# A change to a kernel

A Trainium2 kernel in raw Bass. Each change is traced through the code before it is run; then its result is given, and at the end why.

## The inputs

From the reference program:

~~~python
D_MODEL = 1024
BATCH = 1
SEQ = 512
DEPTH = 1
DEC_BATCH = 1
DEC_SEQ = 64
PAST_LEN = 256
CHUNK = 64
Q_BLOCK = 128
MLA_HEADS = 4
QK_NOPE = 128
QK_ROPE = 64
V_HEAD = 128
Q_LORA = 768
KV_LORA = 256
ROPE_BASE = 10000.0
GMLP_HEADS = 4
GMLP_HEAD_DIM = 128
GMLP_CHUNK = 128
MLA_WIDTH = MLA_HEADS * V_HEAD
GMLP_WIDTH = GMLP_HEADS * GMLP_HEAD_DIM
D_MIX = MLA_WIDTH + GMLP_WIDTH
D_IN = Q_LORA + KV_LORA + QK_ROPE + 2 * GMLP_WIDTH
PEER_HEADS = 8
N_KEYS = 128
N_EXPERTS = N_KEYS * N_KEYS
PEER_TOPK = 16
D_KEY = 256
PEER_BLOCK = 128
DEEPNORM_ALPHA = (2 * DEPTH) ** 0.25
DEEPNORM_BETA = (8 * DEPTH) ** -0.25
EPS = 1e-6
NEG = -1e30
kernel_name = 'hymba_mla_gmlp_peer_deepnorm_stream_step'
_drawn_inputs = setup_inputs
def setup_inputs(seed: int = 0) -> dict:
    key = jax.random.key(seed)
    ks = iter(jax.random.split(key, 40))
    def nrm(shape, s=1.0):
        return jax.random.normal(next(ks), shape, jnp.float32) * s
    L = DEPTH
    D = D_MODEL
    return {
        'x_prompt': nrm((BATCH, SEQ, D)),
        'x_sample': nrm((DEC_BATCH, DEC_SEQ, D)),
        'cache_ckv': nrm((L, DEC_BATCH, PAST_LEN, KV_LORA)),
        'cache_krope': nrm((L, DEC_BATCH, PAST_LEN, QK_ROPE)),
        'c_prompt': nrm((BATCH, D)),
        'c_sample': nrm((DEC_BATCH, D)),
        'ln_in_g': 1.0 + nrm((D,), 0.05),
        'ln_in_b': nrm((D,), 0.02),
        'w_ada': nrm((L, D, 6 * D), 0.2 * D ** -0.5),
        'b_ada': nrm((L, 6 * D), 0.01),
        'w_in': nrm((L, D, D_IN), D ** -0.5),
        'g_q': 1.0 + nrm((L, Q_LORA), 0.05),
        'g_kv': 1.0 + nrm((L, KV_LORA), 0.05),
        'w_uq': nrm((L, Q_LORA, MLA_HEADS * (QK_NOPE + QK_ROPE)), Q_LORA ** -0.5),
        'w_uk': nrm((L, KV_LORA, MLA_HEADS * QK_NOPE), KV_LORA ** -0.5),
        'w_uv': nrm((L, KV_LORA, MLA_HEADS * V_HEAD), DEEPNORM_BETA * KV_LORA ** -0.5),
        'g_v': 1.0 + nrm((L, GMLP_WIDTH), 0.05),
        'b_v': nrm((L, GMLP_WIDTH), 0.02),
        'w_s': nrm((L, GMLP_HEADS, GMLP_CHUNK, GMLP_CHUNK), 0.5 * GMLP_CHUNK ** -0.5),
        'b_s': 1.0 + nrm((L, GMLP_HEADS, GMLP_CHUNK), 0.01),
        'g_out_a': 1.0 + nrm((L, MLA_WIDTH), 0.05),
        'g_out_b': 1.0 + nrm((L, GMLP_WIDTH), 0.05),
        'w_o': nrm((L, D_MIX, D), DEEPNORM_BETA * D_MIX ** -0.5),
        'ln1_g': 1.0 + nrm((L, D), 0.05),
        'ln1_b': nrm((L, D), 0.02),
        'w_pq': nrm((L, D, PEER_HEADS * D_KEY), D ** -0.5),
        'sub_keys': nrm((L, PEER_HEADS, 2, N_KEYS, D_KEY // 2), (D_KEY // 2) ** -0.5),
        'peer_u': nrm((L, N_EXPERTS, D), D ** -0.5),
        'peer_v': nrm((L, N_EXPERTS, D), DEEPNORM_BETA),
        'ln2_g': 1.0 + nrm((L, D), 0.05),
        'ln2_b': nrm((L, D), 0.02),
    }
def setup_inputs(seed=0):
    import zlib
    import numpy as np
    out = dict(_drawn_inputs(seed))
    spreads = {}
    factors = {'b_v': 2.973, 'b_s': 3.676, 'ln2_b': 2.773}
    for name, (base, spread) in spreads.items():
        noise = np.random.default_rng([zlib.crc32(name.encode()), seed]).standard_normal(out[name].shape)
        drawn = base * np.exp(spread * noise) if base else spread * noise
        out[name] = __import__('jax').numpy.asarray(drawn.astype(out[name].dtype))
    for name, factor in factors.items():
        out[name] = (out[name] * factor).astype(out[name].dtype)
    return out
~~~

## The kernel

This version passes the check below. Parts that the changes do not touch are left out, as marked.

~~~python
from contextlib import ExitStack
import concourse.bass as bass
from concourse import mybir
F32 = mybir.dt.float32
F32R = mybir.dt.float32r
U32 = mybir.dt.uint32
ALU = mybir.AluOpType
ACT = mybir.ActivationFunctionType
AX = mybir.AxisListType
P = 128
D = 1024
KD = D // P
SEQ, DEC, PAST = 512, 64, 256
T = SEQ + DEC
# ... lines 15 to 17 left out
NT = len(TILES)
# ... lines 19 to 21 left out
HEADS, NOPE, ROPE, VH = 4, 128, 64, 128
QL, KVL = 768, 256
# ... lines 24 to 34 left out
Z_CKV, Z_KR, Z_GU, Z_GV, Z_N = QK, QK + CK, QK + CK + 1, QK + CK + 1 + GH, QK + CK + 1 + 2 * GH
# ... lines 36 to 38 left out
for _name, _n in VEC_LEN.items():
# ... lines 40 to 47 left out
PTILES = [(0, P), (P, P), (2 * P, P), (3 * P, CHUNK), (T - P, P)]
NPT = len(PTILES)
NDT = 3
ND = NDT * P
HALF, FULL = NDT, NDT + 1
# ... lines 53 to 55 left out
VAR_AT = {c: i + 1 for i, c in enumerate([("centre", FULL), ("var", FULL), ("centre", HALF), ("var", HALF), ("centre", 0), ("var", 0),
# ... lines 57 to 79 left out
CHOSEN = (FULL, HALF, 0, 1, 2)
assert early_by(ND // 4 - 1) == 2 * NGR
GB = 6
RING = 4
ORDER = dict(ada=2 * KD, w_in=Z_KR, w_in2=Z_N - Z_KR, w_uq=6, ada2=8, w_o=1, ada3=4, w_o2=1, ada4=4, w_o3=1, ada5=4,
# ... lines 85 to 97 stand in the diff
GATING_HIGH = (3, GROUP_AT, GROUP_AT + 4, GROUP_AT + 8)
SINGLE = 8
SH1, SC1, GT1, SH2, SC2, GT2 = (KD * i for i in range(6))
def wait(eng, sem, value):
    if not (isinstance(value, int) and value <= 0):
        eng.wait_ge(sem, value)
# ... lines 104 to 117 left out
    def __init__(self, at, i=None, by=0):
        self.at, self.i, self.by = at, i, by
    def __call__(self, times=1, plus=0):
        at = self.at * times + plus
# ... lines 122 to 127 left out
class Chain:
    def __init__(self, eng, sem):
        self.eng, self.sem, self.n = eng, sem, 0
    def __call__(self, ins):
        ins.then_inc(self.sem, 1)
        self.n += 1
        self.eng.wait_ge(self.sem, self.n)
def build(nc, a):
    with ExitStack() as ctx:
        def sem(name):
            return ctx.enter_context(nc.semaphore(name))
        base = 16512
        def at(name, shape, offset, dt=F32):
            return nc.alloc_sbuf_tensor_at(name, shape, dt, offset=base + offset)
        o = 0
        regions = {}
        for name, size in dict(consts=NCONST * 4, vecs=NVEC * 4, ones=512, mod=96 * 4, small=2048, x0=KD * T * 4,
                               hi=KD * T * 4, lo=KD * T * 4, wraw=RING * 4096, wsplit=4 * 4096,
# ... lines 146 to 151 left out
        R = regions
# ... lines 153 to 159 left out
        rstd = at("rstd", [P, NT], R["small"] + 192)
        std = at("std", [P, NT], R["small"] + 224)
        negmax = at("negmax", [P, 32], R["small"] + 256)
# ... lines 163 to 167 left out
        x1_gb = at("x1_gb", [P, 2 * KD], R["small"] + 896)
        fold = at("fold", [P, 2], R["small"] + 960)
        silu_pad = at("silu_pad", [P, KD, 32], R["small"] + 1024)
        x0T = at("x0T", [P, KD, T], R["x0"])
# ... lines 172 to 177 stand in the diff
        x_tok = at("x_tok", [P, NT, D], R["z"])
        val = at("val", [P, VT, HEADS * VH], R["z"])
        r_T = at("r_T", [P, KD, T], R["z"])
        h2T = at("h2T", [P, KD, T], R["z"] + KD * T * 4)
# ... lines 182 to 190 left out
        pq_hi = at("pq_hi", [P, D], R["p"], F32R)
        pq_lo = at("pq_lo", [P, D], R["p"] + 4096, F32R)
        v_tok = at("v_tok", [P, NT, GH * P], R["hi"])
        wsT = at("wsT_sb", [P, GH, P], R["hi"] + 10240)
        bs = at("bs_sb", [P, GH, P], R["hi"] + 12288)
# ... lines 196 to 199 left out
        B = R["z"]
        gt2_main = at("gt2_main", [P, KD, T], R["lo"])
# ... lines 202 to 231 left out
        top_f = at("top_f", [P, NPT, HP, TOPK], B + 94208)
        sel = at("sel", [P, ND], B + 99328)
        h2_half = at("h2_half", [P, D], B + 100864)
        gate_all = at("gate_all", [P, NGR // 2, 4, 3], B + 104960)
        one_i = at("one_i", [P, 4, 4, NK], R["wsplit"])
        one_j = at("one_j", [P, 4, 4, NK], R["wsplit"] + 8192)
        e_hi = at("e_hi", [P, 2, D // 2], B + 105728, F32R)
        e_lo = at("e_lo", [P, 2, D // 2], B + 109824, F32R)
        v_raw = at("v_raw", [P, 3, D], B)
        v_hi = at("v_hi", [P, 2, D], B + 12288, F32R)
        v_lo = at("v_lo", [P, 2, D], B + 20480, F32R)
        ga_hi = at("ga_hi", [P, GROUP, ND], B + 28672, F32R)
        ga_lo = at("ga_lo", [P, GROUP, ND], B + 34816, F32R)
        g_in = at("g_in", [P, 2, NG, GROUP, GS], B + 40960)
        gath = at("gath", [P, GB, D], B + 53248)
        f_full = at("f_full", [P, D], B + 89088)
        f_half = at("f_half", [P, D], B + 93184)
        a_early = at("a_early", [P, 2, ND], B + 97280)
        a_g = at("a_g", [P, 2, ND], B + 105728)
        ga32 = at("ga32", [P, 2, ND], B + 108800)
        act_v = at("act_v", [P, NGR // 2, PER], B + 111872)
        act_g = at("act_g", [P, NGR // 2, PER], B + 112640)
        idx12 = at("idx12", [P, 2, PER], B + 113920, U32)
        act12 = at("act12", [P, 2, PER], B + 114016)
# ... lines 256 to 262 stand in the diff
        perm = consts[:, C_PERM:C_PERM + P]
        cosT = consts[:, C_COS:C_COS + T]
        sinT = consts[:, C_SIN:C_SIN + T]
        iota = consts[:, C_IOTA:C_IOTA + NK]
# ... lines 267 to 273 stand in the diff
        names = """lo_odd silu adaused adaev adat var std xn xT x0e x0o mod h32 hhi hlo whi wlo wused evac sqz rowsA
            cqrow vsum vc2 vvarr vn cqn cqhi cqlo ckvn swap rot gsum gsumev kmm kev vmm vev vtt vte gmm bt sc
            mx ex pn pt pte pv pve rowsB rowr sqa sqb mhi mlo m mean1 rc1 sq1 var1 varr h2 h2hi h2lo smm h2t
# ... lines 277 to 283 stand in the diff
        s_v = [sem(f"v_landed{i}") for i in range(GROUP)]
        s_gi = [sem(f"gates_landed{i}") for i in range(2)]
        s_gw = [sem(f"gates_written{i}") for i in range(2)]
        s_e = [sem(f"early_landed{i}") for i in range(2)]
        s_eo = [sem(f"early_written{i}") for i in range(2)]
        s_er = [sem(f"early_read{i}") for i in range(2)]
# ... lines 290 to 292 left out
        END = {n: SPLIT_AT[n] + ORDER[n] for n in ORDER}
        N_LIN = END["w_pq2"]
        G_PQ = SPLIT_AT["w_pq"]
# ... lines 296 to 298 left out
        MIX = list(range(HEADS, KD)) + list(range(HEADS))
        LACED = range(FIRST["ada2"] // 4, FIRST["ada7"] // 4)
# ... lines 301 to 329 left out
        def _(sp):
            def stream(name, dram):
                width = WIDTH[name] * P
                g0 = RING_AT[name]
# ... lines 334 to 342 stand in the diff
                in_steps(sp, ORDER[name], RING, load)
# ... lines 344 to 350 stand in the diff
                    if b + 2 < NGR:
                        sp.wait_ge(s["elo"], 2 * b + 2)
                        load_early(b + 2)
                    sp.wait_ge(s["eg"], b + 1)
                    sp.dma_start(early[b], e_out[:, b % 2]).then_inc(s_eo[b % 2], 16)
            def load_early(b):
                sp.dma_start(w_raw[:, 2 + b % 2], a["peer_uT"][GROUP * b + EARLY]).then_inc(s_e[b % 2], 16)
            def load_u(g, par, j):
                wait(sp, s["ulo"], g(EARLY, j + 1 - EARLY))
                sp.dma_start(w_raw[:, j], a["peer_uT"][g(GROUP, j)]).then_inc(s_u[j], 16)
            sp.wait_ge(s["wlo"], N_LIN)
# ... lines 362 to 366 left out
            def load_v(g, e):
                wait(sp, s["vlo"], g(GROUP, e + 1 - GROUP))
                src = a["peer_v"].rearrange("(b p) n -> b p n", p=P)[g(GROUP, e)]
                sp.dma_start(v_slot(e), src).then_inc(s_v[e], 16)
            def opening_weights(s0, s1):
                src = gates.rearrange("s j (b i) t -> b j s (i t)", i=GROUP)[0]
                sp.dma_start(g_in[:, 0, s0:s1].rearrange("p s i t -> p s (i t)"), src[:, s0:s1]).then_inc(s_gi[0], 16)
            def load_weights(g, par):
                wait(sp, s["ga"], g(GROUP, -GROUP))
                src = gates.rearrange("s j (b i) t -> b j s (i t)", i=GROUP)[g()]
                sp.dma_start(g_in[:, par].rearrange("p s i t -> p s (i t)"), src).then_inc(s_gi[par], 16)
                sp.dma_start(a_early[:, par], early[g()]).then_inc(s_er[par], 16)
            for i in range(2):
                sp.wait_ge(s_gw[i], 16 * len(range(i, OPEN, 2)))
            opening_weights(0, OPEN)
            sp.wait_ge(s["chose"], NPT)
            sp.wait_ge(s_eo[0], 16)
            sp.dma_start(a_early[:, 0], early[0]).then_inc(s_er[0], 16)
            sp.wait_ge(s["elo"], 2 * NGR)
            load_u(Step(0), 0, 2)
            for i in range(2):
                sp.wait_ge(s_gw[i], 16 * len(range(i, NG - 1, 2)))
# ... lines 389 to 393 left out
            sp.wait_ge(s_gw[1], 16 * len(range(1, NG, 2)))
            for i in range(2):
                sp.wait_ge(s_eo[i], 16 * len(range(i, NGR, 2)))
            sp.wait_ge(s["sele"], NDT)
            def sp_step(g, par, half, edge=None):
# ... lines 399 to 407 left out
                load_weights(after, 1 - par)
                load_u(after, 1 - par, 2)
                for e in range(3):
# ... lines 411 to 424 stand in the diff
            sp.wait_ge(s["ft"], 1)
            store(1)
            sp.wait_ge(s["y"], 3)
# ... lines 428 to 434 stand in the diff
            def low_parts(name, b0=0, b1=None):
                kk = WIDTH[name]
                for b in range(b0, ORDER[name] if b1 is None else b1):
                    slot, g = (RING_AT[name] + b) % RING, (SPLIT_AT[name] + b) % 2
                    wait(pool, s["wlo"], SPLIT_AT[name] + b)
                    pool.wait_ge(s["whi"], SPLIT_AT[name] + b + 1)
                    nc.gpsimd.tensor_tensor(w_lo[:, g, 0:kk * P], w_raw[:, slot, 0:kk * P],
                                            w_hi[:, g, 0:kk * P].bitcast(F32), ALU.subtract).then_inc(s["wlo"], 1)
            def low_blocks(src, high, n):
                for k in range(1, n, 2):
                    pool.wait_ge(s[high], k + 1)
                    nc.gpsimd.tensor_tensor(act_lo[:, k], src[:, k], act_hi[:, k].bitcast(F32), ALU.subtract).then_inc(s["lo_odd"], 1)
# ... lines 447 to 457 stand in the diff
            low_parts("w_uq", 0, 1)
            low_blocks(tmp, "cqhi", QK)
            low_parts("w_uq", 1)
            pool.wait_ge(s["wused"], END["w_uq"])
            pool.dma_start(wsT[:], a["wsT"]).then_inc(s_gm, 16)
            pool.dma_start(bs[:], a["b_s"].partition_broadcast(P)).then_inc(s_gm, 16)
            pool.wait_ge(s["vte"], NT)
            pool.dma_start(a["new_v"], v_tok[0:DEC, SAMPLE, :]).then_inc(s["out"], 16)
            for t, (t0, n) in enumerate(TILES):
# ... lines 467 to 476 left out
            for name in GATING:
                low_parts(name)
            low_parts("w_o5", 0, 1)
# ... lines 480 to 487 left out
            pool.dma_start(skT[:], a["skT"]).then_inc(s_sk, 16)
            low_parts("w_pq2")
            pool.wait_ge(s_const, 32)
            def offsets(r):
                w = r % 4
                wait(pool, s["gmat"], r - 3)
# ... lines 494 to 518 left out
            for j in range(2):
                pool.wait_ge(s["uhi"], j + 1)
                nc.gpsimd.tensor_tensor(w_lo[:, j], w_raw[:, j], w_hi[:, j].bitcast(F32), ALU.subtract).then_inc(s["ulo"], 1)
# ... lines 522 to 531 left out
                    pool.wait_ge(s["gd"], g(PER, u - GB + 1))
                    if looped:
                        pool.sem_inc(s["group"], 1)
                    gather(table, par, u)
# ... lines 536 to 545 stand in the diff
        @block.tensor
        def _(pe):
            def mm(out, lhsT, rhs, start, stop):
                return nc.tensor.matmul(out, lhsT, rhs, start=start, stop=stop)
            def ada_strip(g, n, bank):
                if n == 0:
                    wait(pe, s["adaev"], g)
                part = max((k for k in FIRST if k.startswith("ada") and FIRST[k] <= 4 * g), key=FIRST.get)
# ... lines 554 to 562 stand in the diff
                for n in range(4 * q, 4 * q + 4):
                    ada_strip(g, n, bank)
            def ada_rows(g, bank=7):
                for q in range(2):
                    ada_quad(g, q, bank)
            def ada_columns(g, out):
                pe.wait_ge(s["adaev"], g + 1)
                for j in range(4):
                    ins = mm(out[:, 2 * j:2 * j + 2], cond[:, j * P:(j + 1) * P], fold[:], True, True)
                ins.then_inc(s["adat"], 1)
            pe.wait_ge(s["silu"], 2)
            def opening_ada(g):
                ada_rows(g)
                if g == 0:
# ... lines 577 to 587 stand in the diff
                for t, (t0, n) in enumerate(TILES):
                    out = ps[:, b0, t0:t0 + n] if t < SAMPLE else ps[:, b0 + 1, 0:DEC]
                    ins = nc.tensor.transpose(out, x_tok[0:n, t, k * P:(k + 1) * P], ident[0:n, 0:n])
                ins.then_inc(s["xT"], 1)
            opening_ada(3)
            def linear(name, ready, behind=None, at={}):
                kk, s0 = WIDTH[name], SPLIT_AT[name]
                def one(b, u):
# ... lines 596 to 600 left out
                    wait(pe, s["evac"], b + s0 - 1)
                    for half, (c0, c1) in enumerate(HALVES):
                        n = 0
                        for k in range(kk):
                            if first and half == 0 and ready == "h":
                                pe.wait_ge(s["hlo"], k + 1)
                            elif first and half == 0 and ready is not None:
                                if k % 2:
                                    pe.wait_ge(s["lo_odd"], ODD[ready] + k // 2 + 1)
                                else:
                                    pe.wait_ge(s[ready + "lo"], k // 2 + 1)
# ... lines 612 to 658 left out
            pe.wait_ge(s_cache, 32)
            pe.wait_ge(s_ukv, 32)
# ... lines 661 to 685 left out
            pe.wait_ge(s_gm, 32)
# ... lines 687 to 751 left out
            def gating_group(n, out, moved):
                tl = n // 4
                if n % 4 == 0:
                    pe.wait_ge(s["wlo"], SPLIT_AT["w_o"] + tl + 1)
                wait(pe, s["gsumev"], moved)
# ... lines 757 to 805 left out
            def sum_residual(b, u):
                pe.wait_ge(s["evac"], b + SPLIT_AT["w_o"] + 1)
# ... lines 808 to 817 left out
            for b in range(KD):
                tl = 4 + b // 2
                if b % 2 == 0:
                    pe.wait_ge(s["wlo"], SPLIT_AT["w_o"] + tl + 1)
                if b == 0:
                    pe.wait_ge(s["gsumev"], 16)
                wait(pe, s["evac"], SPLIT_AT["w_o"] + b - 1)
# ... lines 825 to 834 left out
            def opening_queries():
# ... lines 836 to 838 left out
                for k in range(KD):
                    pe.wait_ge(s["h2lo"], k + 1)
                    c = slice(k * P, (k + 1) * P)
                    for b in range(2):
                        g = G_PQ + b
                        hi, lo = (w_hi[:, g % 2, c], w_lo[:, g % 2, c]) if b else (pq_hi[:, c], pq_lo[:, c])
# ... lines 845 to 866 left out
            def sub_scores(b, u):
                if b == 0:
                    pe.wait_ge(s_sk, 16)
                    pe.wait_ge(s["mod"], 4)
                pe.wait_ge(s["evac"], b + G_PQ + 1)
                wait(pe, s["top1"], b - 1)
# ... lines 873 to 881 left out
            def transpose_choices(t):
                t0, n = PTILES[t]
                pe.wait_ge(s["chose"], CHOSEN.index(t) + 1)
                wait(pe, s["onehot"], (t - 1) * P // 4)
# ... lines 886 to 900 left out
            def early_products(n0, n1):
                for n in range(n0, n1):
# ... lines 903 to 905 left out
                    if h == 0:
                        wait(pe, s["eg"], b - 1)
# ... lines 908 to 919 left out
            for r in range(ND // 4):
# ... lines 921 to 923 left out
                wait(pe, s["gst"], r - 1)
# ... lines 925 to 942 left out
            def activations(g, par, j):
                w = (par + j) % 2
                pe.wait_ge(s["ulo"], g(EARLY, j + 1))
                wait(pe, s["ag"], g(EARLY, j - 1))
# ... lines 947 to 957 left out
            def pe_step(g, par, half, edge=None):
# ... lines 959 to 968 left out
                if edge == "tail":
                    pe.wait_ge(s["var2"], VAR_AT["centre", FULL])
# ... lines 971 to 973 left out
                if edge != "tail":
                    activations(g, par, 2)
                    if edge == "first":
                        pe.wait_ge(s["eg"], NGR)
                        pe.wait_ge(s["chose"], NPT)
# ... lines 979 to 986 left out
        def _(act):
            def f(out, in_, func=ACT.Copy, **kw):
                return nc.scalar.activation(out, in_, func, **kw)
            act.wait_ge(s_vec, 16)
            act.wait_ge(s["silu"], 1)
            f(silu_pad[:, :, 0:2], vecs[:, VEC_AT["c"]:VEC_AT["c"] + 16].rearrange("p (k c) -> p k c", c=2),
              ACT.Silu).then_inc(s["silu"], 1)
            def ada_copy(g, bank=7):
                act.wait_ge(s["adaused"], 4 * g + 4)
                wait(act, s["adat"], g)
                f(cond[:], ps[:, bank, :]).then_inc(s["adaev"], 1)
# ... lines 998 to 1000 left out
                f(x0T[:, k], ps[:, b0:b0 + 2, :].rearrange("p b n -> p (b n)")[:, 0:T], ACT.Identity,
                  bias=vec("ln_in_b", k), scale=vec("ln_in_g", k)).then_inc(s["x0o"], 1)
            f(rowsum[:, 31:32], silu_pad[:, 0, 2:3], ACT.Sqrt)
# ... lines 1004 to 1013 stand in the diff
            def first_high(name):
                s0, g0 = SPLIT_AT[name], RING_AT[name]
                act.wait_ge(s_w[g0 % RING], 16 * (g0 // RING + 1))
                wait(act, s["wused"], s0 - 1)
                f(w_hi[:, s0 % 2, 0:WIDTH[name] * P], w_raw[:, g0 % RING, 0:WIDTH[name] * P]).then_inc(s["whi"], 1)
# ... lines 1019 to 1029 left out
            first_high("w_in")
# ... lines 1031 to 1036 left out
            def linear(name, evacuate, at={}, then=None, done=1):
                kk, s0, g0 = WIDTH[name], SPLIT_AT[name], RING_AT[name]
# ... lines 1039 to 1041 left out
                def one(b, u):
                    slot = (g0 + u) % RING
                    if not (isinstance(b, int) and b < done):
                        act.wait_ge(s_w[slot], loads(b, u))
                        wait(act, s["wused"], b + s0 - 1)
                        f(w_hi[:, (s0 + u) % 2, 0:kk * P], w_raw[:, slot, 0:kk * P]).then_inc(s["whi"], 1)
# ... lines 1048 to 1051 left out
                def out(b, u):
# ... lines 1053 to 1055 left out
                    if evacuate is q_blk:
                        wait(act, s["smm"], b + (s0 - G_PQ - 1))
# ... lines 1058 to 1092 left out
            def token_deviations(n):
                act.wait_ge(s["rowr"], n)
                f(std[:], rstd[:], ACT.Sqrt).then_inc(s["std"], 1)
# ... lines 1096 to 1133 left out
            for i in range(GH, KD):
                mix_high(i)
                if i == GH + 1:
                    act.wait_ge(s_w[(RING_AT["w_o5"] + 1) % RING], 16 * ((RING_AT["w_o5"] + 1) // RING + 1))
                    act.wait_ge(s["wused"], SPLIT_AT["w_o5"])
                    f(w_hi[:, (SPLIT_AT["w_o5"] + 1) % 2], w_raw[:, (RING_AT["w_o5"] + 1) % RING]).then_inc(s["whi"], 1)
            linear("w_o5", None, done=2)
            act.wait_ge(s_w[RING_AT["w_pq"] % RING], 16 * (RING_AT["w_pq"] // RING + 1))
            f(pq_hi[:], w_raw[:, RING_AT["w_pq"] % RING]).then_inc(s["whi"], 1)
            act.wait_ge(s_w[(RING_AT["w_pq"] + 1) % RING], 16 * ((RING_AT["w_pq"] + 1) // RING + 1))
            act.wait_ge(s["wused"], G_PQ)
            f(w_hi[:, (G_PQ + 1) % 2], w_raw[:, (RING_AT["w_pq"] + 1) % RING]).then_inc(s["whi"], 1)
# ... lines 1146 to 1151 left out
            for k in range(KD):
# ... lines 1153 to 1158 left out
                if k == 5:
                    act.wait_ge(s_w[RING_AT["w_pq2"] % RING], 16 * (RING_AT["w_pq2"] // RING + 1))
                    act.wait_ge(s["wused"], G_PQ - 1)
                    f(w_hi[:, G_PQ % 2], w_raw[:, RING_AT["w_pq2"] % RING]).then_inc(s["whi"], 1)
# ... lines 1163 to 1182 left out
            def early_high(n):
# ... lines 1184 to 1186 left out
                wait(act, s["emm"], n - 1)
                f(e_hi[:, h], w_raw[:, 2 + b % 2, h * (D // 2):(h + 1) * (D // 2)]).then_inc(s["ehi"], 1)
            def early_activations(n0, n1):
                for n in range(n0, n1):
# ... lines 1191 to 1202 left out
                    if h == 1:
                        act.wait_ge(s["emm"], n + 1)
                        wait(act, s_eo[b % 2], 16 * (b // 2))
                        f(e_out[:, b % 2], ps[:, b % 2, 0:ND], ACT.Gelu_apprx_tanh).then_inc(s["eg"], 1)
            def u_high(g, par, j):
                w = (par + j) % 2
                act.wait_ge(s_u[j], g(16, 16))
                wait(act, s["amm"], g(EARLY, j - 1))
                f(w_hi[:, w], w_raw[:, j]).then_inc(s["uhi"], 1)
# ... lines 1212 to 1249 left out
            def v_high(g, e):
                act.wait_ge(s_v[e], g(16, 16))
                wait(act, s["fmm"], g(GROUP, e - 1))
                f(v_hi[:, e % 2], v_slot(e)).then_inc(s["vhi"], 1)
            def gelu(g, par, i):
                w = (par + i) % 2
                act.wait_ge(s["amm"], g(EARLY, i + 1))
                wait(act, s["ga"], g(GROUP, (-2, -1, 1)[i]))
                f(a_g[:, w], ps[:, 6 + w, 0:ND], ACT.Gelu_apprx_tanh).then_inc(s["ag"], 1)
            def weighted_high(g, e):
                act.wait_ge(s["ga"], g(GROUP, e + 1))
                wait(act, s["fmm"], g(GROUP, e + 1 - GROUP))
# ... lines 1262 to 1290 left out
            def centred_squares(t):
                i, n = LAST_ORDER.index(t), PTILES[t][1]
                act.wait_ge(s["var2"], VAR_AT["centre", t])
                f(y_sq[0:n], y_tok[0:n, t], ACT.Square, bias=negmax[0:n, i:i + 1],
                  accum_out=rowsum[0:n, i:i + 1]).then_inc(s["std2"], 1)
            def last_deviation(t):
                i, n = LAST_ORDER.index(t), PTILES[t][1]
                act.wait_ge(s["var2"], VAR_AT["var", t])
                f(std[0:n, i:i + 1], rstd[0:n, i:i + 1], ACT.Sqrt).then_inc(s["std2"], 1)
            def normalized(t):
                i, n = LAST_ORDER.index(t), PTILES[t][1]
                act.wait_ge(s["rstd2"], i + 1)
                f(y_tok[0:n, t], y_tok[0:n, t], ACT.Identity, bias=rinv[0:n, i:i + 1],
                  scale=rstd[0:n, i:i + 1]).then_inc(s["yn"], 1)
            for t in (FULL, HALF):
# ... lines 1306 to 1311 stand in the diff
            normalized(0)
            last_deviation(1)
            centred_squares(2)
            last_deviation(2)
        @block.vector
        def _(dve):
            v = nc.vector
            step = Chain(dve, s_dve)
            v.memset(silu_pad[:], 0.0).then_inc(s["silu"], 1)
            v.memset(ones[:], 1.0)
            step(v.memset(meanvar[:], 1.0))
            dve.wait_ge(s_const, 16)
            v.tensor_reduce(fold[:], ident.rearrange("p (q r) -> p r q", r=32)[:, 0:2, :], AX.X, ALU.add).then_inc(s["var"], 1)
            for t, (t0, n) in enumerate(TILES):
# ... lines 1326 to 1329 left out
            v.tensor_scalar(rstd[:], meanvar[:, :, 1], EPS, None, ALU.add).then_inc(s["var"], 1)
            dve.wait_ge(s["std"], 1)
            step(v.reciprocal(rstd[:], std[:]))
            for t, (t0, n) in enumerate(TILES):
                v.tensor_scalar(x_tok[0:n, t], x_tok[0:n, t], meanvar[0:n, t, 0:1], rstd[0:n, t:t + 1],
                                ALU.subtract, ALU.mult).then_inc(s["xn"], 1)
            dve.wait_ge(s_vec, 16)
            for k in range(0, KD, 2):
                dve.wait_ge(s["xT"], k + 1)
                b0 = 1 + 2 * (k % 3)
                v.tensor_scalar(x0T[:, k], ps[:, b0:b0 + 2, :].rearrange("p b n -> p (b n)")[:, 0:T], vec("ln_in_g", k),
                                vec("ln_in_b", k), ALU.mult, ALU.add).then_inc(s["x0e"], 1)
# ... lines 1342 to 1361 left out
            def input_low(k):
                dve.wait_ge(s["hhi"], k + 1)
                v.tensor_tensor(act_lo[:, k], tmp[:, k], act_hi[:, k].bitcast(F32), ALU.subtract).then_inc(s["hlo"], 1)
# ... lines 1365 to 1370 left out
            def linear(name, extra=None, done=1):
                kk, s0, g0 = WIDTH[name], SPLIT_AT[name], RING_AT[name]
                def one(b, u):
                    slot, g = (g0 + u) % RING, (s0 + u) % 2
                    if not (isinstance(b, int) and b < done):
                        wait(dve, s["wlo"], b + s0)
# ... lines 1377 to 1388 left out
            def low_rank_squares(b, u):
                dve.wait_ge(s["evac"], b + 1)
                if isinstance(b, int) and b == 0:
                    dve.wait_ge(s["hlo"], KD)
# ... lines 1393 to 1396 left out
            v.tensor_scalar(row(1), pair(6), 1.0 / KVL, EPS, ALU.mult, ALU.add).then_inc(s["cqrow"], 1)
# ... lines 1398 to 1422 left out
            v.tensor_scalar(row(3), pair(4), 1.0 / (GH * P), EPS, ALU.mult, ALU.add).then_inc(s["vvarr"], 1)
# ... lines 1424 to 1431 left out
            dve.wait_ge(s_const, 32)
# ... lines 1433 to 1437 left out
            v.tensor_tensor(krT[:, NEW:], rows[:, 0, SEQ:T], rows[:, 1, SEQ:T], ALU.add).then_inc(s["rot"], 1)
# ... lines 1439 to 1441 left out
            for j in range(2):
                step(v.tensor_tensor(row(2 + j), pair(4 + 2 * j), sinT.rearrange("p (s h) -> p s h", s=2), ALU.mult))
                step(v.tensor_tensor(rows[:, j], qT[:, HEADS + j], cosT, ALU.mult))
                v.tensor_tensor(qT[:, HEADS + j], rows[:, j], rows[:, 2 + j], ALU.add).then_inc(s["rot"], 1)
            dve.wait_ge(s_gm, 32)
# ... lines 1447 to 1456 left out
            v.tensor_tensor(z[:, Z_GV], z[:, Z_GV], z[:, Z_GV + 1], ALU.add).then_inc(s["sqb"], 1)
# ... lines 1458 to 1470 left out
            def gating_residual(n, bank):
                if n % 4 == 3:
                    dve.wait_ge(s["wused"], SPLIT_AT["w_o"] + n // 4 + 1)
                else:
                    dve.wait_ge(s["gsum"], n // 4 * 3 + n % 4 + 1)
                add_residual(x0T, n // 2, n % 2, bank, P).then_inc(s["gsumev"], 1)
            def token_scales(at, n):
# ... lines 1478 to 1482 left out
                v.tensor_scalar(rstd[:], sums, 1.0 / (HEADS * VH), EPS, ALU.mult, ALU.add).then_inc(s["rowr"], 1)
                dve.wait_ge(s["std"], 4 + n // 2)
                step(v.reciprocal(rstd[:], std[:]))
                v.tensor_tensor(spread[:].rearrange("p (t n) -> p t n", n=P), ident.unsqueeze(1).to_broadcast([P, NT, P]),
                                rstd[:].unsqueeze(2).to_broadcast([P, NT, P]), ALU.mult).then_inc(s["rowr"], 1)
# ... lines 1488 to 1497 left out
            for i, (h, t) in enumerate(units):
# ... lines 1499 to 1507 left out
                v.tensor_scalar(negmax[0:n, i:i + 1], rowmax[0:n, i:i + 1], -SCALE, None, ALU.mult).then_inc(s["mx"], 1)
# ... lines 1509 to 1570 left out
            v.tensor_scalar(row(1), pair(6), 1.0 / D, EPS, ALU.mult, ALU.add).then_inc(s["varr"], 1)
# ... lines 1572 to 1683 left out
            for q in range(NG):
                dve.wait_ge(s["selt"], q // PIECES + 1)
                def rows_of(g, k, w):
                    wait(dve, s["gmat"], g(1, -3))
# ... lines 1688 to 1697 left out
            def u_low(g, par, j):
                w = (par + j) % 2
                dve.wait_ge(s["uhi"], g(EARLY, j + 1))
                v.tensor_tensor(w_lo[:, w], w_raw[:, j], w_hi[:, w].bitcast(F32), ALU.subtract).then_inc(s["ulo"], 1)
            def weighted(g, par, e):
# ... lines 1703 to 1709 left out
                wait(dve, s["gahi"], g(GROUP, e - 1))
                wait(dve, s["galo"], g(GROUP, e - 1))
# ... lines 1712 to 1719 left out
            def slot_op(g, par, half, u):
# ... lines 1721 to 1725 left out
                else:
                    dve.wait_ge(s["gd"], g(PER, u))
                    w = act_g[:, g(1, -(NGR // 2)), u:u + 1]
                    v.scalar_tensor_tensor(f_rows[:], gath[:, u % GB], w, f_rows[:], ALU.mult, ALU.add).then_inc(s["gd"], 1)
# ... lines 1730 to 1784 left out
            def product(t, src):
                n = PTILES[t][1]
                v.tensor_tensor(y_tok[0:n, t].rearrange("p (k d) -> p k d", d=P), src.rearrange("p (k d) -> p k d", d=P),
# ... lines 1788 to 1792 left out
            def residual_sum(t):
# ... lines 1794 to 1797 left out
                step(v.tensor_tensor_reduce(y_tok[0:n, t], y_tok[0:n, t], rest, 1.0, 0.0, ALU.add, ALU.add, meanvar[0:n, i, 0:1]))
                v.tensor_scalar(negmax[0:n, i:i + 1], meanvar[0:n, i, 0:1], -1.0 / D, None, ALU.mult).then_inc(s["var2"], 1)
            def variance(t):
                i, n = LAST_ORDER.index(t), PTILES[t][1]
                dve.wait_ge(s["std2"], STD_AT["square", t])
                v.tensor_scalar(rstd[0:n, i:i + 1], rowsum[0:n, i:i + 1], 1.0 / D, EPS, ALU.mult, ALU.add).then_inc(s["var2"], 1)
            def reciprocal_std(t):
                i, n = LAST_ORDER.index(t), PTILES[t][1]
                dve.wait_ge(s["std2"], STD_AT["std", t])
                step(v.reciprocal(rstd[0:n, i:i + 1], std[0:n, i:i + 1]))
# ... lines 1808 to 1819 stand in the diff
            step(v.tensor_tensor(f_half[0:HB], f_half[0:HB], h2_half[0:HB], ALU.add))
            product(HALF, f_half[0:HB])
            variance(FULL)
            residual_sum(HALF)
# ... lines 1824 to 1827 left out
            variance(HALF)
            dense_product(1)
            reciprocal_std(HALF)
            shift(HALF)
            residual_sum(0)
            dense_product(2)
            variance(0)
            residual_sum(1)
            reciprocal_std(0)
# ... lines 1837 to 1843 stand in the diff
            variance(2)
            last_output(1)
            centred_gain(2)
            reciprocal_std(2)
            last_output(2)
_OUTS = dict(y_prompt=(1, SEQ, D), y_sample=(1, DEC, D), ckv_p=(1, 1, SEQ, KVL), kr_p=(1, 1, SEQ, ROPE),
             ckv_s=(1, 1, DEC, KVL), kr_s=(1, 1, DEC, ROPE), new_v=(1, 1, DEC, GH * P))
def layout(x):
# ... lines 1852 to 1858 left out
    w_in = x["w_in"][0]
    kr = w_in[:, QL + KVL:QL + KVL + ROPE]
    w_in = np.concatenate([w_in[:, :QL + KVL], kr, kr, w_in[:, QL + KVL + ROPE:]], axis=1)
# ... lines 1862 to 1877 left out
    out = dict(
# ... lines 1879 to 1882 left out
        ada=x["w_ada"][0].reshape(4, 2, P, 12, 512).transpose(3, 0, 2, 1, 4).reshape(48, P, D),
        w_in=blocked(w_in), w_uq=blocked(w_uq),
# ... lines 1885 to 1903 left out
~~~

## The check

Each version is built for the chip and then run in the instruction-level simulator with its race detector on. The run must end, and the outputs must be finite and agree with the reference within bounds. A version can fail by a data race, a semaphore race, a deadlock, NaN or inf, wrong values, a read of memory that it has not written, or a refusal by the build. The simulator fills memory that was never written with NaN and refuses most reads of bytes that still belong to an earlier tile.

## Change 1, to the kernel above

~~~diff
--- before.py
+++ after.py
@@ -85,13 +85,15 @@
              w_o4=1, ada6=4, w_o5=4, w_pq=2, ada7=KD, w_pq2=HP - 2)
 def stem(name):
     return name.rstrip("234567")
-RING_AT, SPLIT_AT, FIRST = {}, {}, {}
+ASIDE = (1, 2)
+RING_AT, RING_LEN, SPLIT_AT, FIRST = {}, {}, {}, {}
 _g = 0
 for _name, _n in ORDER.items():
     RING_AT[_name] = _g
+    RING_LEN[_name] = 2 * RING if _name == "ada" else _n
     SPLIT_AT[_name] = sum(ORDER[k] for k in SPLIT_AT if not k.startswith("ada"))
     FIRST[_name] = sum(ORDER[k] for k in FIRST if stem(k) == stem(_name))
-    _g += _n
+    _g += RING_LEN[_name]
 WIDTH = {k: QK if k == "w_uq" else KD for k in ORDER}
 GATING = ("w_o", "w_o2", "w_o3", "w_o4")
 GROUP_AT = 7
@@ -172,6 +174,7 @@
         act_hi = at("act_hi", [P, KD, T], R["hi"], F32R)
         act_lo = at("act_lo", [P, KD, T], R["lo"], F32R)
         w_raw = at("w_raw", [P, RING, D], R["wraw"])
+        ada_in = [at(f"ada_in{i}", [P, 4, D], R[where]) for i, where in enumerate(("lo", "hi"))]
         w_hi = at("w_hi", [P, 2, D], R["wsplit"], F32R)
         w_lo = at("w_lo", [P, 2, D], R["wsplit"] + 8192, F32R)
         z = at("z", [P, Z_N, T], R["z"])
@@ -256,7 +259,6 @@
         def v_slot(e):
             return v_raw[:, e] if e < 3 else w_raw[:, 3]
         y_tok = at("y_tok", [P, NPT, D], B + 53248)
-        y_mid = at("y_mid", [P, 2, D], B + 12288)
         y_sq = at("y_sq", [P, D], B + 40960)
         gb2 = at("gb2", [P, 2, D], B)
         ident = consts[:, C_ID:C_ID + P]
@@ -267,7 +269,7 @@
         def vec(name, k):
             return vecs[:, VEC_AT[name] + k:VEC_AT[name] + k + 1]
         ps = ctx.enter_context(nc.psum_tensor("ps", [P, 8, 512], F32))
-        s_const, s_vec, s_cache, s_ukv, s_gm, s_sk, s_gb = map(sem, "s_const s_vec s_cache s_ukv s_gm s_sk s_gb".split())
+        s_const, s_vec, s_cache, s_ukv, s_gm, s_sk, s_ada1_gb = map(sem, "s_const s_vec s_cache s_ukv s_gm s_sk s_ada1_gb".split())
         s_x = [sem(f"x_landed{i}") for i in range(NT)]
         s_w = [sem(f"w_landed{i}") for i in range(RING)]
         s_dve = sem("own_dve")
@@ -277,7 +279,9 @@
             h2te gd idx act wgt rowt rowte fsub fexp top1 chose selt sele offi onehot gmat gst ehi elo emm eg uhi ulo vhi
             vlo amm ag ga gahi galo fmm dots var2 std2 wsm ax group ft prod yt y yn yg rstd2 out otr ote""".split()
         s = {n: sem("s_" + n) for n in names}
-        s_y = sem("y_written")
+        s_ada2_y = sem("ada2_landed_then_y_written")
+        S_ADA = (s_ada1_gb, s_ada2_y)
+        ADA_LANDED = 4 * 16
         s_moved = sem("sums_moved")
         s_g = [sem(f"rows_landed{i}") for i in range(GB)]
         s_u = [sem(f"u_landed{i}") for i in range(EARLY)]
@@ -334,9 +338,9 @@
                 def load(b, u):
                     slot = (g0 + u) % RING
                     held = name if not isinstance(b, int) or b >= RING else \
-                        next((k for k in ORDER if 0 <= g0 + b - RING - RING_AT[k] < ORDER[k]), "ada")
+                        next((k for k in ORDER if 0 <= g0 + b - RING - RING_AT[k] < RING_LEN[k]), "ada")
                     if held.startswith("ada"):
-                        wait(sp, s["adaused"], b + (g0 - RING - RING_AT[held] + FIRST[held] + 1))
+                        wait(sp, s["adaused"], b + (g0 - RING - RING_AT[held] + FIRST[held] + 1 + 4 * len(ASIDE) * (held == "ada")))
                     else:
                         wait(sp, s["wlo"], b + (g0 - RING - RING_AT[held] + SPLIT_AT[held] + 1))
                     sp.dma_start(w_raw[:, slot, 0:width], dram[b]).then_inc(s_w[slot], 16)
@@ -344,7 +348,15 @@
             for t, (t0, n) in enumerate(TILES):
                 src = a["x_prompt"][t0:t0 + n] if t < SAMPLE else a["x_sample"]
                 sp.dma_start(x_tok[0:n, t], src).then_inc(s_x[t], 16)
-            for name in ORDER:
+            for g in range(ORDER["ada"] // 4):
+                for j in range(4):
+                    if g in ASIDE:
+                        sp.dma_start(ada_in[g - 1][:, j], a["ada"][4 * g + j]).then_inc(S_ADA[g - 1], 16)
+                    else:
+                        if g:
+                            sp.wait_ge(s["adaused"], j + 1)
+                        sp.dma_start(w_raw[:, j], a["ada"][4 * g + j]).then_inc(s_w[j], 16)
+            for name in list(ORDER)[1:]:
                 stream(name, a[stem(name)][FIRST[name]:])
             def early_blocks(b0, b1):
                 for b in range(b0, b1):
@@ -411,14 +423,14 @@
                     load_v(after, e)
             each_step(sp, sp_step)
             sp.wait_ge(s["vlo"], NB)
-            sp.dma_start(gb2[:, 0], a["ln2_g"].partition_broadcast(P)).then_inc(s_gb, 16)
-            sp.dma_start(gb2[:, 1], a["ln2_b"].partition_broadcast(P)).then_inc(s_gb, 16)
+            sp.dma_start(gb2[:, 0], a["ln2_g"].partition_broadcast(P)).then_inc(s_ada1_gb, 16)
+            sp.dma_start(gb2[:, 1], a["ln2_b"].partition_broadcast(P)).then_inc(s_ada1_gb, 16)
             def store(t):
                 t0, n = PTILES[t]
                 m = min(n, SEQ - t0)
-                sp.dma_start(a["y_prompt"][t0:t0 + m], y_tok[0:m, t]).then_inc(s_y, 16)
+                sp.dma_start(a["y_prompt"][t0:t0 + m], y_tok[0:m, t]).then_inc(s_ada2_y, 16)
                 if m < n:
-                    sp.dma_start(a["y_sample"], y_tok[m:n, t]).then_inc(s_y, 16)
+                    sp.dma_start(a["y_sample"], y_tok[m:n, t]).then_inc(s_ada2_y, 16)
             for i, t in enumerate((FULL, HALF)):
                 sp.wait_ge(s["y"], i + 1)
                 store(t)
@@ -428,7 +440,7 @@
             store(0)
             sp.wait_ge(s["ft"], 2)
             store(2)
-            sp.wait_ge(s_y, 16 * (NPT + 1))
+            sp.wait_ge(s_ada2_y, ADA_LANDED + 16 * (NPT + 1))
             sp.wait_ge(s["out"], 16 * (1 + 2 * NT))
         @block.gpsimd
         def _(pool):
@@ -447,11 +459,11 @@
             pool.dma_start(vecs[:], a["vecs"]).then_inc(s_vec, 16)
             pool.dma_start(consts[:, 0:C_COS], a["consts"][:, 0:C_COS]).then_inc(s_const, 16)
             pool.wait_ge(s_const, 16)
-            pool.wait_ge(s["adaused"], ORDER["ada"])
+            low_parts("w_in", 0, 1)
+            pool.wait_ge(s["hlo"], KD)
             pool.dma_start(consts[:, C_COS:], a["consts"][:, C_COS:]).then_inc(s_const, 16)
             pool.dma_start(ckvT[:, :, SEQ:NEW], a["cacheT"]).then_inc(s_cache, 16)
             pool.dma_start(krT[:, SEQ:NEW], a["krcacheT"]).then_inc(s_cache, 16)
-            low_parts("w_in", 0, 1)
             pool.dma_start(w_uk[:], a["w_uk"]).then_inc(s_ukv, 16)
             pool.dma_start(w_uv[:], a["w_uv"]).then_inc(s_ukv, 16)
             low_parts("w_in2")
@@ -536,10 +548,10 @@
             each_step(pool, pool_step)
             pool.wait_ge(s["gd"], PER * NGR)
             pool.dma_start(h2_half[0:HB], f_half[HB:P]).then_inc(s_moved, 16)
-            pool.wait_ge(s_gb, 32)
+            pool.wait_ge(s_ada1_gb, ADA_LANDED + 32)
             for i, t in enumerate(LAST_ORDER[:3]):
                 n = PTILES[t][1]
-                pool.wait_ge(s["yn"], i + 1)
+                pool.wait_ge(s["yn"], i + 1 + (t == 0))
                 nc.gpsimd.tensor_tensor(y_tok[0:n, t], y_tok[0:n, t], gb2[0:n, 0], ALU.mult).then_inc(s["yg"], 1)
                 pool.wait_ge(s["yg"], i + 1)
                 nc.gpsimd.tensor_tensor(y_tok[0:n, t], y_tok[0:n, t], gb2[0:n, 1], ALU.add).then_inc(s["y"], 1)
@@ -554,9 +566,15 @@
                 j, i = divmod(n, 2)
                 r = RING_AT[part] + 4 * g + j - FIRST[part]
                 strip = slice(32 * (n % 4), 32 * (n % 4) + 32)
-                if i == 0:
+                aside = g in ASIDE
+                if FIRST[part] == 0 and g > max(ASIDE):
+                    r -= 4 * len(ASIDE)
+                if aside and n == 0:
+                    pe.wait_ge(S_ADA[g - 1], ADA_LANDED)
+                if not aside and i == 0:
                     pe.wait_ge(s_w[r % RING], 16 * (r // RING + 1))
-                ins = mm(ps[strip, bank, :], silu_pad[:, n, :], w_raw[:, r % RING, i * 512:(i + 1) * 512], n < 4, n >= 4)
+                rows_in = ada_in[g - 1][:, j] if aside else w_raw[:, r % RING]
+                ins = mm(ps[strip, bank, :], silu_pad[:, n, :], rows_in[:, i * 512:(i + 1) * 512], n < 4, n >= 4)
                 if i == 1:
                     ins.then_inc(s["adaused"], 1)
             def ada_quad(g, q, bank=7):
@@ -577,11 +595,12 @@
                     pe.wait_ge(s["var"], 1)
                 ada_columns(g, ps[:, 0, 8 * g:8 * g + 8])
             opening_ada(0)
+            opening_ada(1)
             pe.wait_ge(s_const, 16)
             pe.wait_ge(s["xn"], NT)
             for k in range(KD):
-                if k in (2, 5):
-                    opening_ada(1 + k // 3)
+                if k == 3:
+                    opening_ada(2)
                 if k >= 3:
                     pe.wait_ge(s["x0o" if (k - 3) % 2 else "x0e"], (k - 3) // 2 + 1)
                 b0 = 1 + 2 * (k % 3)
@@ -1004,10 +1023,10 @@
             act.wait_ge(s["var"], 2)
             f(std[:], rstd[:], ACT.Sqrt).then_inc(s["std"], 1)
             ada_copy(0)
+            ada_copy(1)
             x0_block(1)
-            ada_copy(1)
+            ada_copy(2)
             x0_block(3)
-            ada_copy(2)
             x0_block(5)
             x0_block(7)
             ada_copy(3)
@@ -1306,6 +1325,9 @@
                 centred_squares(t)
                 last_deviation(t)
                 normalized(t)
+            act.wait_ge(s_ada1_gb, ADA_LANDED + 32)
+            act.wait_ge(s["var2"], VAR_AT["centre", HALF])
+            f(ps[:, 6:8, :].rearrange("p b n -> p (b n)"), gb2[:, 0]).then_inc(s["yn"], 1)
             centred_squares(0)
             last_deviation(0)
             centred_squares(1)
@@ -1808,12 +1830,15 @@
             def shift(t):
                 i, n = LAST_ORDER.index(t), PTILES[t][1]
                 v.tensor_tensor(rinv[0:n, i:i + 1], negmax[0:n, i:i + 1], rstd[0:n, i:i + 1], ALU.mult).then_inc(s["rstd2"], 1)
+            def middle(t):
+                return ps[:, 2 * t - 2:2 * t, :].rearrange("p b n -> p (b n)")
             def centred_gain(t):
                 i = LAST_ORDER.index(t)
-                step(v.scalar_tensor_tensor(y_mid[:, t - 1], y_tok[:, t], negmax[:, i:i + 1], gb2[:, 0], ALU.add, ALU.mult))
+                step(v.scalar_tensor_tensor(middle(t), y_tok[:, t], negmax[:, i:i + 1],
+                                            ps[:, 6:8, :].rearrange("p b n -> p (b n)"), ALU.add, ALU.mult))
             def last_output(t):
                 i = LAST_ORDER.index(t)
-                v.scalar_tensor_tensor(y_tok[:, t], y_mid[:, t - 1], rstd[:, i:i + 1], gb2[:, 1],
+                v.scalar_tensor_tensor(y_tok[:, t], middle(t), rstd[:, i:i + 1], gb2[:, 1],
                                        ALU.mult, ALU.add).then_inc(s["ft"], 1)
             residual_sum(FULL)
             dve.wait_ge(s_moved, 16)
@@ -1837,7 +1862,8 @@
             shift(0)
             residual_sum(2)
             variance(1)
-            dve.wait_ge(s_gb, 32)
+            dve.wait_ge(s_ada1_gb, ADA_LANDED + 32)
+            dve.wait_ge(s["yn"], 4)
             dve.wait_ge(s["var2"], VAR_AT["var", 1])
             centred_gain(1)
             reciprocal_std(1)
~~~

### Trace

1. The diff in order.
   - Constants: `ASIDE = (1, 2)`. `RING_LEN` is 8 for "ada" and `_n` otherwise, and `RING_AT` now sums `RING_LEN`.
   - SBUF: `ada_in`, two [P, 4, D] F32 views at `R["lo"]` and `R["hi"]`. `y_mid` is removed.
   - Semaphores: `s_gb` becomes `s_ada1_gb`, `s_y` becomes `s_ada2_y`, and `ADA_LANDED` is 64.
   - SP: `load` gets new held and wait arithmetic. The opening ada loads are written out. The gb2 and y stores use the renamed semaphores.
   - Pool: `low_parts("w_in", 0, 1)` moves up, `adaused` 16 is replaced by `hlo` KD, and the gb2 and `yn` thresholds change.
   - PE: `ada_strip` reads `ada_in` for groups 1 and 2. `opening_ada(1)` precedes the transposes and `opening_ada(2)` sits at k == 3.
   - ACT: `ada_copy` calls are reordered. gb2 gain is copied to PSUM banks 6 and 7 with a `yn` increment.
   - DVE: the `y_mid` role moves to PSUM banks 0-1 (t=1) and 2-3 (t=2), with new waits.

2. Does the ring arithmetic still agree between loader and readers? Group 0 has r = 0..3, slots 0..3, and PE waits `s_w[j]` ≥ 16. Group 3 has r = 12 + j - 8 = 4 + j, slot j, and PE waits 32. SP loads group 3 into `w_raw[:, j]` after `adaused` ≥ j + 1, which is group 0's row j read (`if i == 1: ins.then_inc(s["adaused"], 1)`). Each slot receives exactly two opening loads. `RING_AT["w_in"]` is now 8, so its block 0 expects 16 * (8 // 4 + 1) = 48: the third load. The loader and the reader agree.

3. Does a w_in load overwrite a group 3 row still being read? For b = 0, g0 + b - RING = 4, inside `RING_LEN["ada"]` = 8, so held is "ada". The wait is 8 - 4 - 0 + 0 + 1 + 8 = 13, the count after group 3's row 0. For b = 3 it is 16. For b ≥ 4 held is w_in itself. For ada2, `FIRST` is 16 and the added term is zero because held is not exactly "ada"; `FIRST[part] == 0` also excludes ada2 in `ada_strip`. Every later `RING_AT` moves by 8, a multiple of RING, so slots are the same and the counts `16 * (g0 // RING + 1)` fall by 32, matching two fewer loads per slot.

4. Are the new buffers in bounds and landed? Each takes 4 * 4096 = 16384 bytes inside a region of KD * T * 4 = 18432 bytes. Every group has four DMAs of +16 on its own semaphore, and PE waits for the full 64 before strip n = 0. The Trainium skill warns that an intermediate count proves nothing when DMAs in flight together share a semaphore; only the total of the four is used here. The bytes are F32, as `w_raw` was, and the matmul shape [P, 32] by [P, 512] is unchanged.

5. Who next writes `lo` and `hi`? `act_hi` is written by ACT after `ada_copy(3)`, since `first_high` and what follows come later in its program. `ada_copy(3)` waits `adaused` ≥ 16, so groups 1 and 2 have been read. `act_lo` is written in `input_low` after `hhi`, hence after that too. `wsT`, `bs` and `v_tok` come after the w_uq wait. `cond` is needed by the laced ada groups while the activations live, so it is not in these bytes. Some small early scratch declarations are left out; no printed line puts one in `lo` or `hi`.

6. Does the opening still run through? PE rows(0), then columns(0) wait `adaev` 1, given by `ada_copy(0)`. Rows(1) need `adaev` 1 and 64 on `s_ada1_gb`. `ada_copy(1)` needs `adaused` 8 and `adat` 1, both produced before PE's wait for `adaev` 2. PE then transposes k = 0, 1, 2. ACT's `x0_block(1)` needs k = 1, so `ada_copy(2)` is reached while PE waits in `opening_ada(2)`. Then k = 4 needs `x0o` 1, already done, and k = 6 needs `x0o` 2, from `x0_block(3)`. k = 7 needs `x0e` 3, from DVE's k = 4. After k = 7, blocks 5 and 7 finish and `ada_copy(3)` meets `opening_ada(3)`. There is no cycle. SP blocks only at group 3, after groups 1 and 2 were issued.

7. Do the opening PSUM banks collide? Rows go to bank 7, columns to bank 0, transposes to banks 1 to 6. The next rows wait `adaev` g, so ACT has finished reading bank 7. The `cond` overwrite waits `adat` g. Both hazards are held.

8. Can Pool stall at `hlo` KD? `low_parts("w_in", 0, 1)` needs `whi` 1, from `first_high`, whose load needs `adaused` 13. `hlo` comes from DVE after ACT's `hhi`. The second consts load is first needed at `dve.wait_ge(s_const, 32)`, after `low_rank_squares` has waited `hlo` KD. The caches are guarded by `s_cache` 32 on PE. Nothing printed before `hlo` asks for the delayed loads, so this closes.

9. Can the renamed semaphores be met by the wrong increments? The gb2 DMAs follow `sp.wait_ge(s["vlo"], NB)`, long after PE passed 64. The first y store follows `y` 1. Later waits are 64 + 32 = 96 and 64 + 16 * 6 = 160: five tiles plus one extra store for the split tile. The totals match the increments.

10. Is the `yn` count right? ACT increments it for FULL, HALF, the gain copy, then tile 0: 1, 2, 3, 4. Pool waits i + 1 + (t == 0): 1, 2, 4. DVE waits 4 before `centred_gain(1)`, covering the gain copy. To reach 4, ACT needs `centred_squares(1)` and `normalized(0)`; DVE has already issued `residual_sum(1)`, `reciprocal_std(0)` and `shift(0)`. DVE's `variance(1)` needs the tile 1 square, which precedes `normalized(0)`. No cycle. ACT's wait for 96 depends on SP finishing its steps and on `vlo` NB, and centre HALF was already needed by `normalized(HALF)`.

11. Are the new operands legal? `centred_gain` takes `y_tok` from SBUF and the gain from PSUM; `last_output` takes `middle` from PSUM and `gb2[:, 1]` from SBUF. The Trainium skill allows a VectorE instruction one PSUM tensor input, and each has exactly one. All PSUM writes are F32, 1024 elements over two banks. The ACT copy writes [P, 1024], the same width.

12. Are banks 6 and 7 free when ACT writes them? `activations` and `gelu` use banks 6 + w, and ACT itself read the last of those. PE's tail waits `VAR_AT["centre", FULL]` and then does work in lines left out, perhaps the residual for HALF; ACT waits centre HALF, which covers DVE's use of that. What the residual sums of tiles 0, 1, 2 read is left out, so a later use of these banks cannot be excluded, but none is printed.

13. Are banks 0 to 3 free? DVE writes bank 0 only in `centred_gain(1)`, after `dense_product(2)` and `residual_sum(2)` in its own program. Those are the last dense and residual consumers, so any PE output they read has finished. ACT's tail reads `y_tok`, not these banks. `step` waits for the write before `last_output` reads it, and t=2 uses a separate pair.

14. Ring counts, opening order, semaphore totals and operand rules all close. The riskiest new access is ACT's write of banks 6 and 7, closed on the printed code by `act.wait_ge(s["var2"], VAR_AT["centre", HALF])`, with the remaining doubt in the unprinted residual lines. The forecast is a pass.

Verdict before the run: it passes the check (chance of passing: 84 in 100).

### Result

The version passed the check.

## Why change 1 passed

A near version failed with a data race:

~~~text
RaceCondition: Single-core race (core 0)
WRITE(w_raw_70) without proper synchronization with prior op WRITE(w_raw_70) that updates w_landed0 to 32, but this WRITE only waited on w_landed0 >= 16. Both are SDMA packets (numbered per (queue, engine) ring, over the whole run, in the order their producers registered them): prior is packets on HWDGE queue of SP (qSPDynamicHW) engines 0,1,2,3,4,5,6,7,8,9,10,11,12,13,14,15 (#17 on engine 0); current is packets on HWDGE queue of SP (qSPDynamicHW) engines 0,1,2,3,4,5,6,7,8,9,10,11,12,13,14,15 (#21 on engine 0): same ring (engine 0), but no packet from #17 up to (not including) #21 carries DMB  [cut]
[cut]
~~~

From that version to this one:

~~~diff
--- before.py
+++ after.py
@@ -341,5 +341,5 @@
                         next((k for k in ORDER if 0 <= g0 + b - RING - RING_AT[k] < RING_LEN[k]), "ada")
                     if held.startswith("ada"):
-                        wait(sp, s["adaused"], b + (g0 - RING - RING_AT[held] + FIRST[held] + 1))
+                        wait(sp, s["adaused"], b + (g0 - RING - RING_AT[held] + FIRST[held] + 1 + 4 * len(ASIDE) * (held == "ada")))
                     else:
                         wait(sp, s["wlo"], b + (g0 - RING - RING_AT[held] + SPLIT_AT[held] + 1))
~~~

The tightest place is the reuse of the four `w_raw` slots after the opening ada groups. Groups 1 and 2 now go to `ada_in`, but PE still counts their rows in `adaused`. The ring has lost those eight rows; the semaphore has not.

Slot 0 takes group 0, then group 3, then `w_in` block 0. PE increments `adaused` to 13 only after reading row 0 of group 3, and it first waits `s_w[0]` ≥ 32. The term `4 * len(ASIDE) * (held == "ada")` makes SP wait 8 - 4 - 0 + 0 + 1 + 8 = 13 before it loads block 0; blocks 1 to 3 wait 14, 15 and 16. So the group 3 load has landed and been read.

The near version lacks that term and waits 5 to 8, counts that group 1's rows meet through `ada_in`. Group 3's load may then still be in flight. Its message says so: the prior write "updates w_landed0 to 32", while the next "only waited on w_landed0 >= 16", the landing that group 0's read had proved. Issue from one SP queue does not order the two writes; the Trainium skill, in its DMA page, leaves that to the completion semaphore. That rule and the code's own count decide the case.

On a chip. No chip run of this version is shown, and a pass in the simulator leaves that open.

The trace in hindsight. Step 3 decided it: it counted 13 for block 0 and 16 for block 3, the values the near version lacks. It asked only about a row still being read; the near run shows the load itself could still be in flight, and the same wait closes both. 

Step 5 guessed where `cond` lies and relied on left-out scratch declarations. Steps 12 and 13 rested on left-out tail and residual lines for banks 0 to 3, 6 and 7. The pass settles those doubts for the simulator's check only.

To carry over. When some loads leave a ring for another buffer but their reader still increments the shared counter, recount each slot-reuse wait: the ring index and the counter now differ by the rows moved aside.
